# A change to a kernel

A Trainium2 kernel in raw Bass. Each change is traced through the code before it is run; then its result is given, and at the end why.

## The inputs

From the reference program:

~~~python
D_MODEL = 1024
BATCH = 1
SEQ = 512
DEPTH = 1
DEC_BATCH = 8
DEC_SEQ = 4
PAST_LEN = 4096
PAGE_SIZE = 128
N_BRANCH = 4
BRANCH_W = D_MODEL // N_BRANCH
GDN_H = 4
GDN_DK = 64
GDN_DV = BRANCH_W // GDN_H
HG_H = 4
HG_DK = 64
HG_DV = BRANCH_W // HG_H
SSD_H = 8
SSD_P = BRANCH_W // SSD_H
SSD_N = 64
SSD_G = 2
ML_H = 4
ML_DK = 64
ML_DV = BRANCH_W // ML_H
CONV_K = 4
CHUNK = 64
D_FF = -(-8 * D_MODEL // (3 * 256)) * 256
EPS = 1e-6
NEG = -1e30
GDN_CONV_W = 2 * GDN_H * GDN_DK + GDN_H * GDN_DV
SSD_CONV_W = SSD_H * SSD_P + 2 * SSD_G * SSD_N
IN_SPLITS = (GDN_CONV_W, GDN_H * GDN_DV, GDN_H, GDN_H,
             HG_H * HG_DK, HG_H * HG_DK, HG_H * HG_DV, HG_H * HG_DV,
             SSD_H * SSD_P, SSD_CONV_W, SSD_H,
             ML_H * ML_DK, ML_H * ML_DK, ML_H * ML_DV, ML_H * ML_DV, ML_H, ML_H,
             N_BRANCH * D_MODEL)
kernel_name = 'hybrid_gdn_hgrn2_ssd_mlstm_step'
~~~

The reference program's inputs, by name, type and shape:

~~~text
x_prompt: float32 [1, 512, 1024]
x_sample: float32 [8, 4, 1024]
c_prompt: float32 [1, 1024]
c_sample: float32 [8, 1024]
state_gdn: float32 [1, 8, 4, 64, 64]
state_gdn_conv: float32 [1, 8, 3, 768]
state_hgrn: float32 [1, 8, 4, 64, 64]
state_ssd: float32 [1, 8, 8, 64, 32]
state_ssd_conv: float32 [1, 8, 3, 512]
state_mlstm_c: float32 [1, 8, 4, 64, 64]
state_mlstm_n: float32 [1, 8, 4, 64]
state_mlstm_m: float32 [1, 8, 4]
ada_w: float32 [1, 1024, 6144]
ada_b: float32 [1, 6144]
norm1_w: float32 [1, 1024]
norm2_w: float32 [1, 1024]
w_in: float32 [1, 1024, 7960]
gdn_conv_w: float32 [1, 4, 768]
gdn_conv_b: float32 [1, 768]
gdn_a_log: float32 [1, 4]
gdn_dt_bias: float32 [1, 4]
gdn_norm_w: float32 [1, 64]
hg_lb_logits: float32 [1, 256]
hg_norm_w: float32 [1, 64]
ssd_conv_w: float32 [1, 4, 512]
ssd_conv_b: float32 [1, 512]
ssd_a_log: float32 [1, 8]
ssd_dt_bias: float32 [1, 8]
ssd_d: float32 [1, 8]
ssd_norm_w: float32 [1, 256]
ml_b_i: float32 [1, 4]
ml_b_f: float32 [1, 4]
ml_norm_w: float32 [1, 64]
w_branch: float32 [1, 4, 256, 1024]
w_out: float32 [1, 1024, 1024]
ffn_w_in: float32 [1, 1024, 5632]
ffn_w_out: float32 [1, 2816, 1024]
final_norm_w: float32 [1024]
~~~

## The kernel

This version passes the check below. Parts that the changes do not touch are left out, as marked.

~~~python
from contextlib import ExitStack
import numpy as np
import concourse.bass as bass
from concourse import mybir
F32 = mybir.dt.float32
F32R = mybir.dt.float32r
U32 = mybir.dt.uint32
ALU = mybir.AluOpType
ACT = mybir.ActivationFunctionType
AX = mybir.AxisListType
P = 128
D = 1024
KD = D // P
T = 512
B0, C0, SCR = 5120, 8704, 11264
NB, ND = 8, 4
# ... lines 17 to 22 stand in the diff
DK = 64
EPS = 1e-6
BIG = 1e30
R = 4
SLOT = 2048
MIX_ORDER = [0, 1, 2, 9, 10, 4, 5, 6, 11, 12, 13]
# ... lines 29 to 33 left out
GQ, GK, GV, GZ, HQ, HF, HI, HG, SZ, SX, SB, SC, MQ, MK, MV, MO = 0, 2, 4, 6, 8, 10, 12, 14, 16, 18, 20, 21, 22, 24, 26, 28
BR = [GV, GV + 1, HI, HI + 1, SX, SX + 1, MV, MV + 1]
CONV_G, CONV_S = [0, 1, 2, 3, 4, 5], [18, 19, 20, 21]
R_G, R_S, R_M, NR, R_I, R_B = 4, 32, 64, 96, 96, 100
T_G, T_S, T_M, NCOL = 0, 4, 12, 16
LEVELS = [1, 2, 4, 8, 16, 32]
Y_BANK = [6, 0, 2, 6, 0]
# ... lines 41 to 46 stand in the diff
PIECE = KF // 2 * P
M_GATE = len(Z_TILES)
M_WOUT = M_GATE + 4 * KD
M_FFA = M_WOUT + KD
M_FFB = M_FFA + 2 * KF
K_ID, K_B64, K_ONE, K_NEGS, K_RST, K_OWN, K_SGN, K_SUM = 0, 128, 256, 384, 416, 960, 968, 969
# ... lines 53 to 55 left out
def host_constants():
# ... lines 57 to 67 left out
    c[:NS, K_NEGS:K_NEGS + NS] = np.where((m <= l) & (m // ND == l // ND), 0, -BIG)
    reset = np.ones(TA)
    reset[0:T:DK] = 0
    reset[T::ND] = 0
    c[:, K_RST:K_RST + TA] = reset
    c[:NS, K_OWN:K_OWN + NB] = i[:NS, None] // ND == np.arange(NB)
# ... lines 74 to 76 left out
class Chain:
    def __init__(self, sem, stages):
        self.sem, self.stages = sem, stages
        self.at = {(t, name): n for n, (t, name, _) in enumerate(stages)}
    def begin(self, eng, t, name):
        n = self.at[(t, name)]
        if n:
            eng.wait_ge(self.sem, n)
    def after(self, eng, t, name):
        eng.wait_ge(self.sem, self.at[(t, name)] + 1)
# ... lines 87 to 210 left out
def shared_order(chains):
    free = {"pe": 0.0, "dve": 0.0, "act": 0.0}
    at = {c: 0 for c in chains}
# ... lines 214 to 221 left out
    while unit < UNITS or any(at[c] < len(chains[c]) for c in chains):
# ... lines 223 to 240 left out
        if split < (EARLY if late is None else len(mix_tiles)):
            e, side = stage_ // 2, stage_ % 2
            need = ("hi", split, e) if side else ("half", split - (1 if split == len(mix_tiles) - 1 else 2), e)
            if need in when:
                eng = "dve" if side else "act"
                start = max(free[eng], when[need], late if split >= EARLY else 0.0)
                if best is None or start <= best[0]:
                    best = (start, "x", split, ("lo" if side else "hi") + str(e), eng)
        if unit < UNITS:
# ... lines 250 to 254 left out
            if kind == "mix":
                needs.append(("lo", v, part_ // 2))
# ... lines 257 to 300 left out
def trunk(nc, A, O):
    ctx = ExitStack()
    with ctx:
        ctx.enter_context(nc.allow_non_contiguous_dma(reason="state vectors, a few KB"))
        def sb(name, shape):
            return ctx.enter_context(nc.sbuf_tensor(name, shape, F32))
        def sem(name):
            return ctx.enter_context(nc.semaphore(name))
        ps = ctx.enter_context(nc.psum_tensor("ps", [P, 8, 512], F32))
# ... lines 310 to 322 left out
        pair_buf = (Er, Vr)
# ... lines 324 to 326 left out
        S_h = sb("S_h", [P, 2, DK])
        S_s = sb("S_s", [P, 4, 32])
        S_cn = sb("S_cn", [P, 2, 2, DK])
        S_c, S_n = S_cn[:, 0], S_cn[:, 1]
        Q_n = sb("Q_n", [P, 2, NB])
        eG = sb("eG", [P, 2, NB])
# ... lines 333 to 347 stand in the diff
        ada_rows = part(4744, 2048)
        cT = part(C0 - 256, KD * 32).rearrange("p (k b) -> p k b", b=32)
        xT0 = part(0, KD * TA).rearrange("p (k n) -> p k n", n=TA)
        xT = xT0
        Q_s, Q_g, Q_h, Q_c = (pj[:, f:f + 2, :].rearrange("k a n -> k (a n)")[:, 0:1024].rearrange("k (p b v) -> k p b v", p=2, b=NB)
                              for f in (SZ, GZ, HG, SB))
        wx_hi = ctx.enter_context(nc.sbuf_tensor("wx_hi", [P, 2, 512], F32R))
        vrow = part(4488, 2 * P).rearrange("p (a c) -> p a c", a=2)
        wsm = part(C0, KD * P).rearrange("p (k r) -> p k r", k=KD)
        wsm_lo, wsm_hi = (scr_parts[:, at:at + KD * P].rearrange("p (k r) -> p k r", k=KD) for at in (C0, C0 + KD * P))
# ... lines 358 to 367 left out
        s_acc, s_spad, s_tail, s_hist = part(B0, 1088), part(B0 + 1088, 224), part(B0 + 1312, 512), part(B0 + 2720, 512)
        hD, hQ, hQK, hEf = (part(C0 + 512 * n, 512) for n in range(4))
        hKdV = part(C0 + 1024, 1024)
        S_h1, S_h2, S_h3 = (part(C0 + 2048 + P * n, P).rearrange("k (p v) -> k p v", p=2) for n in range(3))
        hKdV_s = part(C0 + 2048, 512)
# ... lines 373 to 379 stand in the diff
            return (b[:, n % R, :].rearrange("p (k c) -> p k c", k=KD)[:, 4 * e:4 * e + 4, c * P:(c + 1) * P] for b in (ring, ring_parts))
        last_tile = 2 * len(MIX_ORDER) - 1
        def mix_hi(i, e):
            b = wx_hi[:, e, :] if i % 2 == 0 or i == last_tile else pj_parts[:, MO + e, 0:512]
# ... lines 384 to 390 stand in the diff
        rms = [[Er[:, :], Vr[:, :]]] + [[pj[:, f, :], pj[:, f + 1, :]] for f in (0, 2, 8)]
        gates = [pj[:, f, :] for f in GBUF] + [Er[:, :], Vr[:, :]]
        def piece(m):
            if m < M_GATE:
                n, e = first["z"] + m // 2, m % 2
                return n, ring[:, n % R, :].rearrange("p (k c) -> p k c", k=KD)[:, :, e * P:(e + 1) * P]
            if m < M_WOUT:
                n, e = first["gate"] + (m - M_GATE) // 2, m % 2
                return n, ring[:, n % R, :].rearrange("p (k e c) -> p k e c", k=KD, e=2)[:, :, e, :]
            if m < M_FFA:
                n, e = first["wout"] + (m - M_WOUT) // 2, m % 2
                return n, ring[:, n % R, :].rearrange("p (k c) -> p k c", k=KD)[:, :, e * P:(e + 1) * P]
            if m < M_FFB:
                n, e = first["ffa"] + (m - M_FFA) // 2, m % 2
                return n, ring[:, n % R, :].rearrange("p (k e c) -> p k e c", k=KD, e=2)[:, :, e, :]
            n = first["ffb"] + m - M_FFB
            return n, ring[:, n % R, 0:PIECE].rearrange("p (k c) -> p k c", c=P)
        def parts(m):
            n = KD if m < M_FFB else KF // 2
# ... lines 410 to 418 left out
        d_cst, d_vec, d_x, d_c, d_wsm, d_row, d_hist, d_st = (sem(n) for n in
            ("d_cst", "d_vec", "d_x", "d_c", "d_wsm", "d_row", "d_hist", "d_st"))
        d_q = {n: sem(f"d_q_{n}") for n in ("gdn", "hgrn", "ssd", "mlstm")}
        d_wb = [sem("d_wb0"), sem("d_wb1")]
        d_xout, d_xin = sem("d_xout"), sem("d_xin")
        d_tail_g, d_tail_s = sem("d_tail_g"), sem("d_tail_s")
# ... lines 425 to 430 stand in the diff
        z_ready, rows_out = sem("z_ready"), sem("rows_out")
        q_out = {n: sem(f"q_out_{n}") for n in ("ssd", "gdn", "hgrn", "mlstm")}
        x_split_hi, x_split, x_half = sem("x_split_hi"), sem("x_split"), sem("x_half")
        h_split_hi, h_split = sem("h_split_hi"), sem("h_split")
        rms_ready, branch_ready = sem("rms_ready"), sem("branch_ready")
        merged = sem("merged")
        squared, summed = sem("squared"), sem("summed")
        y_ready, y_done, y_act, y_dve = (sem(n) for n in ("y_ready", "y_done", "y_act", "y_dve"))
        w_in_slot = [sem(f"w_in_slot{n}") for n in range(R)]
        w_used = sem("w_used")
        d_ada = [sem(f"d_ada{n}") for n in range(4)]
        x_turned, x_copied, x_squared, x_summed, turned = (sem(n) for n in ("x_turned", "x_copied", "x_squared", "x_summed", "turned"))
        zeroed, c_clear = sem("zeroed"), sem("c_clear")
        x_done, x_read = sem("x_done"), sem("x_read")
        tile_read = sem("tile_read")
        lin_done, lin_read = sem("lin_done"), sem("lin_read")
        stored = sem("stored")
        pre_s, gdn_s, hgrn_s, rest_s, mid_s = sem("pre"), sem("gdn"), sem("hgrn"), sem("rest"), sem("mid")
# ... lines 449 to 451 left out
        gdn = Chain(gdn_s, [s for t in (PRE, *PAIRS) for s in gdn_stages(t)])
        hgrn = Chain(hgrn_s, [s for t in (PRE, *PAIRS) for s in hgrn_stages(t)])
# ... lines 454 to 462 left out
        first, n = {}, 0
# ... lines 464 to 480 left out
        def landed(eng, slot, n):
            if isinstance(n, int):
# ... lines 483 to 485 left out
        block = ctx.enter_context(nc.Block())
        @block.sync
        def _(sp):
# ... lines 489 to 495 left out
            def load(kind, slot, idx):
                full = ring[:, slot, :]
                if kind in ("ada1", "ada2", "mixer", "z", "wout"):
# ... lines 499 to 503 left out
                    dst = full.rearrange("p (k c) -> p k c", k=KD)
                    for h in range(2):
                        sp.dma_start(dst[:, 4 * h:4 * h + 4, :], src[:, 4 * h:4 * h + 4, bass.ds(c0, 256)]).then_inc(w_in_slot[slot], 16)
                elif kind == "gate":
                    dst = full.rearrange("p (k e c) -> p k e c", k=KD, e=2)
                    for e in range(2):
                        c0 = C_GATE + (2 * (idx % 2) + e) * D + idx // 2 * P
                        sp.dma_start(dst[:, :, e, :], kp("w_in")[:, :, c0:c0 + P]).then_inc(w_in_slot[slot], 16)
                elif kind == "ffa":
                    dst = full.rearrange("p (k e c) -> p k e c", k=KD, e=2)
                    for e in range(2):
                        sp.dma_start(dst[:, :, e, :], kp("ffn_w_in")[:, :, bass.ds(idx * P + e * FF, P)]).then_inc(w_in_slot[slot], 16)
                else:
                    dst = full[:, 0:11 * P].rearrange("p (k c) -> p k c", c=P)
                    e, d = idx
                    for k0, k1 in ((0, 6), (6, 11)):
                        sp.dma_start(dst[:, k0:k1, :], kp("ffn_w_out")[:, 11 * e + k0:11 * e + k1, bass.ds(d * P, P)]).then_inc(w_in_slot[slot], 16)
# ... lines 521 to 537 left out
            def ada_apart(idx):
                dst = ada_piece(pj, idx).rearrange("p (k c) -> p k c", k=KD)
                for h in range(2):
                    sp.dma_start(dst[:, 4 * h:4 * h + 4, :], kp("ada_w")[:, 4 * h:4 * h + 4, bass.ds(ADA_ORDER[idx] * 256, 256)]).then_inc(d_ada[idx - R], 16)
# ... lines 542 to 561 left out
            def store(dst, src):
                sp.dma_start(dst, src).then_inc(stored, 16)
# ... lines 564 to 568 left out
            def qheads(dst, S, name):
                for p in range(2):
                    for q in range(2):
                        sp.dma_start(dst[:, 2 * p + q].rearrange("b k v -> k b v"), S[q * DK:(q + 1) * DK, p]).then_inc(q_out[name], 16)
            for n in range(R + 2, len(loads)):
# ... lines 574 to 580 left out
                if n == SSD_OUT:
                    rest.after(sp, NT, "s_statec")
                    for p in range(2):
                        for q in range(2):
                            sp.dma_start(Q_c[q * DK:(q + 1) * DK, p], A["state_mlstm_c"][0, :, 2 * p + q].rearrange("b k v -> k b v")).then_inc(d_q["mlstm"], 16)
                    for g in range(2):
                        for j in range(4):
                            sp.dma_start(O[13][0, :, 4 * g + j].rearrange("b n v -> n b v"), Qs(Q_s)[g * DK:(g + 1) * DK, j]).then_inc(q_out["ssd"], 16)
# ... lines 589 to 601 left out
                if n == 10:
                    for p in range(2):
                        for q in range(2):
# ... lines 605 to 607 left out
                            sp.dma_start(Q_n[at, p, :], A["state_mlstm_n"][0, :, h].rearrange("b k -> k b")).then_inc(d_q["mlstm"], 16)
# ... lines 609 to 646 left out
            for idx in range(R):
                sp.wait_ge(w_split, M_GATE + 2 * (counts["gate"] - R + idx) + 2)
# ... lines 649 to 651 left out
            for idx in range(R):
                sp.wait_ge(w_split, M_WOUT + 2 * idx + 2)
                load("ffa", slot_of("ffa", idx), idx)
            with sp.Fori(0, 4) as i:
                for r in range(R):
                    sp.wait_ge(w_split, i * (2 * R) + (M_FFA + 2 * r + 2))
                    load("ffa", slot_of("ffa", r), i * R + (R + r))
            for idx in range(5 * R, counts["ffa"]):
                sp.wait_ge(w_split, M_FFA + 2 * (idx - R) + 2)
                load("ffa", slot_of("ffa", idx), idx)
            for idx in range(R):
                sp.wait_ge(w_split, M_FFB - 2 * (R - idx) + 2)
                load("ffb", slot_of("ffb", idx), (idx % 2, idx // 2))
            with sp.Fori(0, 3) as i:
                for r in range(R):
                    sp.wait_ge(w_split, i * R + (M_FFB + r + 1))
# ... lines 668 to 674 left out
            for name, n in (("ssd", 8), ("gdn", 4), ("hgrn", 4), ("mlstm", 4)):
                sp.wait_ge(q_out[name], 16 * n)
# ... lines 677 to 679 left out
        def _(pool):
# ... lines 681 to 696 left out
        def _(pe):
            def mm(out, lhsT, rhs, start=True, stop=True):
                return pe.matmul(out, lhsT, rhs, start=start, stop=stop, skip_group_check=True)
# ... lines 700 to 757 left out
            def three(out, wh, wl, hi, lo, start, stop):
                mm(out, wh, hi, start, False)
                mm(out, wl, hi, False, False)
                return mm(out, wh, lo, False, stop)
# ... lines 762 to 1163 left out
            def rest_pe():
# ... lines 1165 to 1185 left out
                for t in range(NT + 1):
# ... lines 1187 to 1244 left out
                    for b in range(NB):
                        for j in range(4):
                            for g in range(2):
                                last = mm(ps[32 * j:32 * j + 32, 2 + g, ND * b:ND * b + ND], Qs(Q_s)[half(g), j, b, :],
                                          qs[half(g), j, ND * b:ND * b + ND], False, b == NB - 1)
# ... lines 1250 to 1259 left out
                for t in range(NT + 1):
                    w = P if t < NT else NS
                    c = slice(t * P, t * P + w)
# ... lines 1263 to 1294 left out
                    else:
                        rest.begin(pe, t, "m_out")
                        pe.wait_ge(d_q["mlstm"], 128)
# ... lines 1298 to 1300 left out
                        outputs(t, 2, on, v(bD), S_n, Q_n[:, :, :].unsqueeze(3).to_broadcast([P, 2, NB, DK]), f(bQ), 256).then_inc(rest_s, 1)
# ... lines 1302 to 1314 left out
                                      cst[0:NS, K_OWN:K_OWN + NB])
                        last.then_inc(rest_s, 1)
                        yield
            gens = {"g": gdn_pe(), "h": hgrn_pe(), "s": rest_pe()}
            for chain, t, name, engine in order:
                if engine == "pe" and chain == "x":
# ... lines 1321 to 1326 stand in the diff
                n = len(hi)
# ... lines 1328 to 1341 stand in the diff
                        pe.wait_ge(gate_read, k - 1)
                    product(k, 2 * (k % 2), *h_parts)
                if 2 <= k < 6:
                    n = k - 2
                    mid.begin(pe, 0, f"o_ss{n}")
                    for f in range(2):
                        for h in range(2):
                            last = mm(ps[:, 4 + 2 * f + h, 0:HN], ones if n == 2 else b64, rms[n][f][:, h * HN:(h + 1) * HN])
                    last.then_inc(mid_s, 1)
                if k >= M_GATE + LAG:
                    j = k - M_GATE - LAG
# ... lines 1353 to 1357 left out
                    if j >= 2:
                        pe.wait_ge(lin_read, j - 1)
                    for h in range(2):
                        for kk in range(2):
                            last = mm(ps[:, 4 + 2 * (j % 2) + h, 0:HN], wb_slot[d % 2][:, 2 * n + kk, :],
                                      pj[:, BR[2 * n + kk], h * HN:(h + 1) * HN], kk == 0, kk == 1)
                    last.then_inc(lin_done, 1)
            pe.drain().then_inc(mid_s, 1)
            mid.begin(pe, 0, "ss2")
# ... lines 1367 to 1373 stand in the diff
            pe.drain().then_inc(mid_s, 1)
            mid.begin(pe, 0, "ffa")
            pe.wait_ge(act_split, KD + 1)
            def ffa(idx, par):
                later = not isinstance(idx, int) or idx >= 2
                if later:
                    pe.wait_ge(tile_read, idx + (tiles_before["ffa"] - 1))
                product(M_FFA, 2 * par, *h_parts, at=idx * 2 + M_FFA)
                if later:
                    pe.wait_ge(lin_read, idx + (4 * KD - 1))
                product(M_FFA + 1, 4 + 2 * par, *h_parts, at=idx * 2 + (M_FFA + 1))
            pe.wait_ge(w_split, M_FFA + 2)
            for k in range(KD):
# ... lines 1387 to 1395 stand in the diff
            with pe.Fori(0, KF // 2 - 1) as i:
                for r in range(2):
                    ffa(i * 2 + (2 + r), r)
            pe.drain().then_inc(mid_s, 1)
            def ffb(d, par, kind):
                if kind == "later":
# ... lines 1402 to 1408 stand in the diff
                ffb(d, d, "first" if d == 0 else "second")
                if d:
                    sum_squares(d - 1, KD)
            for d in range(2, KD):
                ffb(d, d % 2, "later")
                sum_squares(d - 1, KD)
            def turn(t, bank, k0=0):
                w = P if t < NT else NS
                for k in range(k0, KD):
                    if t == 0:
                        pe.wait_ge(y_ready, k + 1)
                    last = tr(ps[0:w, bank + k // 4, (k % 4) * P:(k % 4 + 1) * P], xT[:, k, t * P:t * P + w])
# ... lines 1421 to 1424 left out
            pe.wait_ge(tile_read, tiles_before["ffb"] + KD)
# ... lines 1426 to 1437 left out
        def _(act):
            pre.begin(act, 0, "silc")
            act.wait_ge(d_c, 32)
            act.activation(ctok(pj)[0:NB + 1, :], ctok(pj)[0:NB + 1, :], ACT.Silu).then_inc(pre_s, 1)
            def ada_out(b):
                act.wait_ge(w_used, 2 * b + 2)
                act.activation(ada_rows[:, ADA_CHUNK[b] * P:ADA_CHUNK[b] * P + 512], ps[:, (2, 3, 6, 7)[b], :], ACT.Copy).then_inc(rows_out, 1)
            for d in range(KD):
# ... lines 1446 to 1448 left out
                act.activation(xT0[:, d, 0:T], ps[:, 6 * (d % 2), :], ACT.Copy)
                act.activation(xT0[:, d, T:TA], ps[:, 6 * (d % 2) + 1, 0:NS], ACT.Copy)
# ... lines 1451 to 1453 left out
            def rsqrt(chain, name, dst, src, scale):
                chain.begin(act, 0, name)
                act.wait_ge(zeroed, 2)
                act.activation(dst, src, ACT.Ln, scale=scale, bias=colp[:, 3:4])
                act.drain()
                act.activation(dst, dst, ACT.Exp, scale=-0.5)
                act.drain().then_inc(chain.sem, 1)
            two = lambda b: b.rearrange("p (h n) -> p h n", h=2)
            def weights_high(i, e):
                raw, _ = mix_weights(i, e)
# ... lines 1464 to 1470 left out
                act.activation(mix_hi(i, e), raw, ACT.Copy).then_inc(x_split_hi, 1)
            act.wait_ge(x_summed, 1)
            rsqrt(pre, "rs1", two(rstd[:, :]), ps[:, 4:6, 0:HN], 1.0 / D)
# ... lines 1474 to 1476 left out
            for k in range(KD):
                if k % 4 == 0:
                    act.wait_ge(normed, tile_count(k) - 1)
                    act.activation(h_hi[:, k:k + 4, T:TA], hT[:, k:k + 4, T:TA], ACT.Copy).then_inc(h_split_hi, 1)
                act.wait_ge(normed, tile_count(k))
                act.activation(h_hi[:, k, 0:T], hT[:, k, 0:T], ACT.Identity, bias=mod[:, k, 0:1]).then_inc(h_split_hi, 1)
# ... lines 1483 to 1486 left out
            def read_group(g):
# ... lines 1488 to 1490 left out
                if kind == "mix":
                    f, h = 2 * MIX_ORDER[v // 2] + v % 2, part_ % 2
                    if f == SZ:
                        act.wait_ge(q_out["ssd"], 128)
                    act.activation(pj[:, f, h * HN:(h + 1) * HN], ps[:, h, 0:HN], ACT.Copy).then_inc(x_read, 1)
                elif kind == "ada":
                    act.activation(rstd[:, 0:512], ps[:, 0, :], ACT.Copy).then_inc(x_read, 1)
                else:
                    c0 = 16 + 4 * v
                    act.activation(mod[:, c0:c0 + 4, :].rearrange("p c b -> p (c b)"), ps[:, 1, 0:36], ACT.Copy).then_inc(x_read, 1)
            def gdn_act():
                for n, f in enumerate(CONV_G):
                    gdn.begin(act, PRE, f"g_silu{n}")
                    act.activation(pj[:, f, :], g_acc[:, 544 * (n % 2):544 * (n % 2 + 1)], ACT.Silu).then_inc(gdn_s, 1)
# ... lines 1505 to 1512 left out
                for t in PAIRS:
# ... lines 1514 to 1518 left out
                    act.activation(gT[0:w, 0:n4], ps[0:w, 4, 0:n4], ACT.Copy).then_inc(gdn_s, 1)
                    yield
                    for n in levels_of(t)[1:]:
                        gdn.begin(act, t, f"g_xc{n}")
                        act.activation(gX[0:w, 0:n4], ps[0:w, 4, 0:n4], ACT.Copy).then_inc(gdn_s, 1)
                        yield
                    gdn.begin(act, t, "g_skc")
                    if t < NT:
                        act.activation(g_w[:, 0:256], ps[:, 4, P:P + 256], ACT.Copy)
                        act.activation(g_sk.rearrange("k (j b x) -> k b j x", j=2, b=2),
                                       ps[:, 4:6, :].rearrange("k b (a x) -> k b a x", x=P)[:, :, 0:4:3, :], ACT.Copy)
                        act.drain().then_inc(gdn_s, 1)
                    else:
                        act.activation(g_sk[:, 0:2 * w], ps[:, 4, 0:2 * w], ACT.Copy).then_inc(gdn_s, 1)
                    yield
            def hgrn_act():
# ... lines 1535 to 1543 left out
                for m in range(2):
                    act.activation(kg[:, m, :], pj[:, HF + m, :], ACT.Sigmoid, scale=-1.0)
                for m in range(2):
                    act.activation(pj[:, HQ + m, :], pj[:, HQ + m, :], ACT.Silu)
# ... lines 1548 to 1570 left out
            def rest_act():
                rest.begin(act, PRE, "s_whi")
                act.wait_ge(d_wsm, 80)
                act.activation(wsm_hi, wsm, ACT.Copy).then_inc(rest_s, 1)
# ... lines 1575 to 1577 left out
                z, e, ln = (rowbuf(scr, n) for n in range(3))
                act.activation(two(Vr[0:32, :]), ps[R_I:P, 2:4, 0:HN], ACT.Sigmoid)
# ... lines 1580 to 1589 left out
                act.activation(RK(scr), RK(scr), ACT.Exp)
# ... lines 1591 to 1593 left out
                for n, f in enumerate(CONV_S):
                    rest.begin(act, PRE, f"s_silu{n}")
                    act.activation(pj[:, f, :], s_acc[:, 544 * (n % 2):544 * (n % 2 + 1)], ACT.Silu).then_inc(rest_s, 1)
# ... lines 1597 to 1611 left out
            def high(m, at=None, n_at=None):
                n, src = piece(m)
                landed(act, n % R, n if n_at is None else n_at)
                if m >= 2:
                    act.wait_ge(w_done, (m if at is None else at) + (-1))
                hi, _ = parts(m)
                act.activation(hi, src, ACT.Copy).then_inc(w_split_hi, 1)
            rest.after(act, NT, "m_normc")
            high(0)
            hgrn.after(act, PAIRS[-1], "h_outc1")
            high(1)
# ... lines 1623 to 1634 stand in the diff
            for z in (SZ, SZ + 1):
                act.activation(pj[:, z, :], pj[:, z, :], ACT.Silu).then_inc(z_ready, 1)
            act.drain()
            for z in (MO, MO + 1):
                act.activation(pj[:, z, :], pj[:, z, :], ACT.Sigmoid).then_inc(z_ready, 1)
            for m in range(M_GATE + 2):
                n = m - 2
                high(m + 2)
                if m < M_GATE:
                    z_out(m)
                else:
                    gate_out(m - M_GATE)
                if n >= 0:
                    mid.begin(act, 0, f"o_rs{n}")
                    for f in range(2):
                        act.activation(two(rms[n][f]), ps[:, 4 + 2 * f:6 + 2 * f, 0:HN], ACT.Ln,
# ... lines 1651 to 1656 left out
            high(M_GATE + 4)
            gate_out(2)
            for z in (GZ, GZ + 1, HG, HG + 1):
                act.activation(pj[:, z, :], pj[:, z, :], ACT.Silu).then_inc(z_ready, 1)
            for k in range(3, 4 * KD):
                if k == GBUF.index(SB):
                    act.wait_ge(q_out["mlstm"], 64)
                if k == len(GBUF):
                    act.wait_ge(branch_ready, 1)
                high(M_GATE + k + 2)
                gate_out(k)
                if k >= LAG + 4 and (k - LAG) % 4 == 0 and k < 4 * KD - 3:
                    merged_high((k - LAG) // 4 - 1)
            for d in range((4 * KD - 4 - LAG) // 4, 6):
# ... lines 1671 to 1674 left out
            for j in range(KD):
                high(M_WOUT + j + 2)
            rsqrt(mid, "rs2", two(rstd[:, :]), ps[:, 4:6, 0:HN], 1.0 / D)
            act.wait_ge(normed, KD + 3)
            act.activation(h_hi[:, :, T:TA], hT[:, :, T:TA], ACT.Copy).then_inc(high_done, 1)
            for k in range(KD):
                act.wait_ge(normed, KD + k + 4)
                act.activation(h_hi[:, k, 0:T], hT[:, k, 0:T], ACT.Identity, bias=mod[:, 24 + k, 0:1]).then_inc(high_done, 1)
            def ff_act(i, r, last=False):
                e = r % 2
                m = M_FFA + 2 * ((r + 1) % R) if not last else M_FFB
                for q in range(2):
                    at = i * 2 + (M_FFA + 2 + q)
                    high(m + q, at=at, n_at=i + (first["ffa"] + 1) if not last else None)
# ... lines 1689 to 1695 stand in the diff
            ff_act(KF - 2, 0)
            for k in range(8):
                act.activation(f_hi[k], pj[:, 8 + k, :], ACT.Copy).then_inc(act_hi, 1)
            ff_act(KF - 1, 1, last=True)
            mid.after(act, 0, "ffac")
            for k in range(8, KF):
                act.activation(f_hi[k], pj[:, 8 + k, :], ACT.Copy).then_inc(act_hi, 1)
            with act.Fori(0, 3) as i:
                for r in range(R):
                    high(M_FFB + (2 + r) % R, at=i * R + (M_FFB + 2 + r), n_at=i * R + (first["ffb"] + 2 + r))
            for q in range(2):
                high(M_FFB + 14 + q)
            rsqrt(mid, "rs3", two(rstd[:, :]), ps[:, 4:6, 0:HN], 1.0 / D)
# ... lines 1709 to 1714 left out
        def _(dve):
            MUL, ADD, SUB = ALU.mult, ALU.add, ALU.subtract
            def tt(out, a, b, op):
                r = dve.tensor_tensor(out, a, b, op)
                dve.drain()
                return r
# ... lines 1721 to 1732 left out
            def done(chain):
                dve.drain().then_inc(chain.sem, 1)
# ... lines 1735 to 1744 left out
            for d in range(KD):
                dve.wait_ge(x_copied, d + 1)
                dve.tensor_tensor(hT[:, d, :], xT0[:, d, :], xT0[:, d, :], MUL).then_inc(x_squared, 1)
            def ada_bias(c0, c1):
                return vt[:, V_ADAB + c0:V_ADAB + c1].unsqueeze(2).to_broadcast([P, c1 - c0, 9])
            def first_modulation(k0):
                for c in (k0, KD + k0):
                    tt(mod[:, c:c + 4, :], ps[:, 2 + k0 // 4, c * 9:(c + 4) * 9].rearrange("p (c b) -> p c b", b=9), ada_bias(c, c + 4), ADD)
                coefficients(V_N1, 0, k0, k0 + 4)
            def coefficients(w0, c0, a=0, b=KD):
                ts(coef[:, a:b, :], mod[:, c0 + KD + a:c0 + KD + b, :], 1.0, None, ADD)
                tt(coef[:, a:b, :], coef[:, a:b, :], vt[:, w0 + a:w0 + b].unsqueeze(2).to_broadcast([P, b - a, 9]), MUL)
            def normalise_samples(x, c0, a=0, b=KD):
                hs = hT[:, a:b, T:TA]
                h4 = hs.rearrange("p k (b t) -> p k b t", t=ND)
                tt(hs, x[:, a:b, T:TA], rstd[:, T:TA].unsqueeze(1).to_broadcast([P, b - a, NS]), MUL)
                tt(h4, h4, coef[:, a:b, 1:9].unsqueeze(3).to_broadcast([P, b - a, NB, ND]), MUL)
                dve.tensor_tensor(h4, h4, mod[:, c0 + a:c0 + b, 1:9].unsqueeze(3).to_broadcast([P, b - a, NB, ND]), ADD)
            def normalise(x, k):
                dve.scalar_tensor_tensor(out=hT[:, k, 0:T], in0=x[:, k, 0:T], scalar=coef[:, k, 0:1], in1=rstd[:, 0:T],
                                         op0=MUL, op1=MUL).then_inc(normed, 1)
            def weights_low(i, e):
                raw, lo = mix_weights(i, e)
                dve.wait_ge(x_split_hi, 2 * i + e + 1)
                dve.tensor_tensor(lo, raw, mix_hi(i, e).bitcast(F32), SUB).then_inc(x_split, 1)
# ... lines 1770 to 1773 left out
            for k0 in (0, 4):
# ... lines 1775 to 1781 left out
                dve.tensor_tensor(h_lo[:, k0:k0 + 4, T:TA], hT[:, k0:k0 + 4, T:TA], h_hi[:, k0:k0 + 4, T:TA].bitcast(F32), SUB).then_inc(h_split, 1)
                for k in range(k0, k0 + 4):
# ... lines 1784 to 1786 left out
                    dve.scalar_tensor_tensor(out=h_lo[:, k, 0:T], in0=hT[:, k, 0:T], scalar=mod[:, k, 0:1],
                                             in1=h_hi[:, k, 0:T].bitcast(F32), op0=ADD, op1=SUB).then_inc(h_split, 1)
# ... lines 1789 to 1807 left out
            two = lambda b: b.rearrange("p (h n) -> p h n", h=2)
# ... lines 1809 to 1964 left out
            def decays(t, w, D, bank, row, chain):
# ... lines 1966 to 1971 left out
                dve.tensor_tensor(D4, D4, neg(t).unsqueeze(1).to_broadcast([w, 4, l]), ADD).then_inc(chain.sem, 1)
# ... lines 1973 to 2053 left out
            def gdn_dve():
                yield from gdn_pre()
                for t in PAIRS:
# ... lines 2057 to 2085 left out
                    dve.tensor_tensor(D_, D_, neg(t).unsqueeze(1).to_broadcast([P, 8, DK]), ADD).then_inc(gdn_s, 1)
# ... lines 2087 to 2217 left out
            def rest_dve():
                yield from rest_pre()
                for t in range(NT + 1):
# ... lines 2221 to 2279 left out
                    for j in range(4):
                        grow(Qs(Q_s)[:, j], eR[:, j, :].unsqueeze(2).to_broadcast([P, NB, 32]),
# ... lines 2282 to 2284 left out
                for t in range(NT + 1):
                    w = P if t < NT else NS
                    c = slice(t * P, t * P + w)
# ... lines 2288 to 2312 left out
                    if t < NT:
                        for b, (S, S_next) in enumerate(((S_cn, S_cn1), (S_cn1, S_cn))):
# ... lines 2315 to 2319 left out
                            if b == 1:
                                for at, dst in ((0, pj[:, MV:MV + 2, c]), (P, f(den))):
                                    dve.tensor_copy(dst.rearrange("k p (b l) -> k b p l", b=2),
# ... lines 2323 to 2334 left out
                    tt(den[:, 0:2 * w], den[:, 0:2 * w], ps[:, 2, 0:2 * w], ALU.max)
                    dve.reciprocal(den[:, 0:2 * w], den[:, 0:2 * w])
                    dve.drain()
                    tt(pj[:, MV:MV + 2, c], pj[:, MV:MV + 2, c], f(den), MUL)
# ... lines 2339 to 2342 left out
                    if t == NT:
                        rest.begin(dve, t, "m_statec")
                        grow(Q_c[:, :, :, :], eR[:, 0:2, :].unsqueeze(3).to_broadcast([P, 2, NB, DK]),
# ... lines 2346 to 2361 left out
            rest.after(dve, NT, "m_normc")
            dve.wait_ge(x_read, GROUPS)
            tt(mod[:, 16:48, :], mod[:, 16:48, :], ada_bias(16, 48), ADD)
            done(mid)
            def low(m, at=None):
                _, src = piece(m)
# ... lines 2368 to 2375 stand in the diff
                if n == 2:
                    dve.wait_ge(z_ready, 2)
                for f in range(2):
                    o = pj[:, BR[2 * n + f], :]
                    if n == 2:
# ... lines 2381 to 2386 stand in the diff
                dve.wait_ge(rms_ready, n + 1)
                for f in range(2):
# ... lines 2389 to 2394 stand in the diff
                if n != 2:
                    dve.wait_ge(z_ready, (6, 8, 2, 4)[n])
                    for f in range(2):
# ... lines 2398 to 2410 stand in the diff
                lift = ps[:, 4 + 2 * (k % 2):6 + 2 * (k % 2), 0:HN]
                gate_t = two(gates[k % len(gates)])
                out = merged_t(pj, k // 4)
                if k % 4 == 0:
                    dve.tensor_tensor(two(out), gate_t, lift, MUL).then_inc(lin_read, 1)
                    dve.drain()
                else:
                    dve.tensor_tensor(two(Rr[:, :]), gate_t, lift, MUL).then_inc(lin_read, 1)
# ... lines 2419 to 2426 left out
            done(mid)
            merged_low(6)
            merged_low(7)
            dve.wait_ge(d_xin, 16)
            def residual(pieces, d, c0):
# ... lines 2432 to 2442 stand in the diff
                if n + d >= 2:
                    dve.wait_ge(summed, n + d - 1)
                dve.tensor_tensor(pair_buf[d % 2][:, :], xT[:, d, :], xT[:, d, :], MUL).then_inc(squared, 1)
            for d in range(KD):
                low(M_WOUT + d + 2)
                residual(M_WOUT + d + 1, d, 16)
# ... lines 2449 to 2451 left out
            normalise_samples(xT, 24)
            dve.drain().then_inc(normed, 1)
            normalise(xT, 0)
            dve.wait_ge(high_done, 1)
            dve.tensor_tensor(h_lo[:, :, T:TA], hT[:, :, T:TA], h_hi[:, :, T:TA].bitcast(F32), SUB).then_inc(act_split, 1)
            for k in range(KD):
                if k + 1 < KD:
                    normalise(xT, k + 1)
                dve.wait_ge(high_done, k + 2)
                dve.scalar_tensor_tensor(out=h_lo[:, k, 0:T], in0=hT[:, k, 0:T], scalar=mod[:, 24 + k, 0:1],
                                         in1=h_hi[:, k, 0:T].bitcast(F32), op0=ADD, op1=SUB).then_inc(act_split, 1)
# ... lines 2463 to 2474 stand in the diff
            def ff_low(k):
                dve.wait_ge(act_hi, KD + k + 1)
                dve.tensor_tensor(f_lo[k], pj[:, 8 + k, :], f_hi[k].bitcast(F32), SUB).then_inc(act_split, 1)
            ff_dve(KF - 2, 0)
            for k in range(8):
                ff_low(k)
            ff_dve(KF - 1, 1, last=True)
            mid.begin(dve, 0, "ffac")
            done(mid)
            for k in range(8, KF):
                ff_low(k)
            for d in range(KD):
                if d < KD - 1:
                    low(M_FFB + 2 * d + 2)
                    low(M_FFB + 2 * d + 3)
                residual(M_FFB + 2 * d + 2, d, 40)
                square(d, KD)
                dve.drain()
                dve.tensor_scalar(xT[:, d, :], xT[:, d, :], vt[:, V_NF + d:V_NF + d + 1], None, MUL).then_inc(y_ready, 1)
# ... lines 2494 to 2506 left out
    at = NT * D + 2 * D + (idx - R) * SLOT
# ... lines 2508 to 2516 left out
def rowbuf(scr, n):
    return scr[0:NR, B0 + 544 * n:B0 + 544 * (n + 1)]
def RS(scr):
    return rowbuf(scr, 1)
def RK(scr):
    return rowbuf(scr, 0)
def RN(scr):
    return rowbuf(scr, 3)
def Qs(Q):
    return Q[:, :, :, :].rearrange("k p b v -> k (p b v)").rearrange("k (j b v) -> k j b v", j=4, b=NB)
def merged_t(pj, d):
    return pj[:, MERGED[d], :]
# ... lines 2529 to 2536 left out
_OUTS = [(1, T, D), (NB, ND, D)] + _state_shapes(1) + _state_shapes(NB)
def kernel(**inputs):
# ... lines 2539 to 2542 left out
    for name in _INS + ["const"]:
        a = host_constants() if name == "const" else np.ascontiguousarray(inputs[name])
        arrays[f"in_{name}_dram"] = a
        args[name] = nc.dram_tensor(f"in_{name}_dram", a.shape, mybir.dt.from_np(a.dtype), kind="ExternalInput").ap()
    outs = [nc.dram_tensor(f"out_{i}_dram", shape, F32, kind="ExternalOutput").ap() for i, shape in enumerate(_OUTS)]
# ... lines 2548 to 2550 left out
~~~

## The check

Each version is built for the chip and then run in the instruction-level simulator with its race detector on. The run must end, and the outputs must be finite and agree with the reference within bounds. A version can fail by a data race, a semaphore race, a deadlock, NaN or inf, wrong values, a read of memory that it has not written, or a refusal by the build. The simulator fills memory that was never written with NaN and refuses most reads of bytes that still belong to an earlier tile.

## Change 1, to the kernel above

~~~diff
--- before.py
+++ after.py
@@ -17,6 +17,9 @@
 NS = NB * ND
 TA = T + NS
 HN = TA // 2
+NA = 256
+NBK = TA - NA
+NPJ, H_LO, H_HI = 46, 30, 38
 NT = T // P
 FF = 2816
 KF = FF // P
@@ -41,6 +44,7 @@
 SSD_OUT, GDN_OUT, HGRN_OUT = 23, 28, 32
 ADA_ORDER = [0, 1, 4, 5, 2, 3, 6, 7]
 MERGED, MERGED_HI = [0, 1, 2, 3, 6, 7, 8, 9], [14, 15, 16, 17, 28, 29, 4, 5]
+F_HI = list(range(8)) + list(range(H_HI, H_HI + 8)) + list(range(H_LO, H_LO + KF - 16))
 GBUF = [10, 11, 24, 25, 20, 21]
 Z_TILES = [2 * g + c for g in Z_ORDER for c in range(2)]
 LAG = 8
@@ -333,15 +337,15 @@
         eH = sb("eH", [P, 2, NB])
         eR = sb("eR", [P, 4, NB])
         twice = [("ring", [P, R, SLOT]),
-                 ("hT", [P, KD, TA]),
-                 ("pj", [P, 30, TA]),
-                 ("scr", [P, SCR]),
-                 ("high", [P, KD, TA])]
+                 ("pj", [P, NPJ, TA]),
+                 ("scr", [P, SCR])]
         guards = [nc.sbuf_tensor(name, shape, F32) for name, shape in twice]
-        ring, hT, pj, scr, _ = (g.__enter__() for g in guards)
+        ring, pj, scr = (g.__enter__() for g in guards)
         for g in reversed(guards):
             g.__exit__(None, None, None)
-        ring_parts, hT_parts, pj_parts, scr_parts, h_hi = (ctx.enter_context(nc.sbuf_tensor(name + "_parts", shape, F32R)) for name, shape in twice)
+        ring_parts, pj_parts, scr_parts = (ctx.enter_context(nc.sbuf_tensor(name + "_parts", shape, F32R)) for name, shape in twice)
+        hT = pj[:, H_LO:H_LO + KD, :]
+        h_lo, h_hi = (pj_parts[:, at:at + KD, :] for at in (H_LO, H_HI))
         x_out = nc.dram_tensor("x_scratch", [P, KD * TA], F32, kind="Internal").ap()
         def part(at, n):
             return scr[:, at:at + n]
@@ -373,7 +377,6 @@
         hKd, hV = hKdV_s[:, 0:256], hKdV_s[:, 256:512]
         h_Ue = part(C0, 2048)
         hrow2 = part(C0 + 1600, 512)
-        h_lo = hT_parts[:, :, :]
         w_hi, w_lo = ([scr_parts[:, B0 + (2 * e + q) * PIECE:B0 + (2 * e + q + 1) * PIECE] for e in range(2)] for q in range(2))
         def mix_weights(i, e):
             n, c = load_of[("mixer", i // 2)], i % 2
@@ -384,7 +387,7 @@
             return b.rearrange("p (k c) -> p k c", c=P)
         m_hi = [pj_parts[:, f, :] for f in MERGED_HI]
         m_lo = [pj_parts[:, f, :] for f in MERGED]
-        f_hi = [pj_parts[:, i, :] for i in range(8)] + [h_hi[:, i, :] for i in range(8)] + [h_lo[:, i, :] for i in range(KF - 16)]
+        f_hi = [pj_parts[:, i, :] for i in F_HI]
         f_lo = [pj_parts[:, 8 + i, :] for i in range(KF)]
         wb_slot = [kg[:, :, :].rearrange("p a n -> p (a n)")[:, 0:KD * P].rearrange("p (n c) -> p n c", c=P),
                    pj[:, 22:24, :].rearrange("p a n -> p (a n)")[:, 0:KD * P].rearrange("p (n c) -> p n c", c=P)]
@@ -425,6 +428,7 @@
         w_split_hi, w_split = sem("w_split_hi"), sem("w_split")
         w_done = sem("w_done")
         gate_read = sem("gate_read")
+        summed_a = sem("summed_a")
         act_hi, act_split = sem("act_hi"), sem("act_split")
         normed = sem("normed")
         high_done = sem("high_done")
@@ -1321,6 +1325,15 @@
                     unit_part(t, int(name[-1]))
                 elif engine == "pe":
                     next(gens[chain])
+            def five(bank, wh, wl, hi, lo, start, stop):
+                step = abs(hi - lo)
+                both = pj_parts[:, min(hi, lo):max(hi, lo) + 1:step, 0:NA]
+                a, b = ps[:, bank, :], ps[:, bank + 1, 0:NBK]
+                mm(a.rearrange("p (t n) -> p t n", t=2), wh, both, start, False)
+                mm(b, wh, pj_parts[:, hi, NA:TA], start, False)
+                mm(b, wh, pj_parts[:, lo, NA:TA], False, False)
+                mm(a[:, 0:NA], wl, pj_parts[:, hi, 0:NA], False, stop)
+                return mm(b, wl, pj_parts[:, hi, NA:TA], False, stop)
             def product(m, bank, hi, lo, start=True, stop=True, at=None, tiles_split=None, tiles=act_split):
                 pe.wait_ge(w_split, (m if at is None else at) + 1)
                 wh, wl = parts(m)
@@ -1328,14 +1341,9 @@
                 for k in range(n):
                     if tiles_split is not None:
                         pe.wait_ge(tiles, tiles_split + k + 1)
-                    for h in range(2):
-                        c = slice(h * HN, (h + 1) * HN)
-                        o = ps[:, bank + h, 0:HN]
-                        mm(o, wh[:, k, :], hi[k][:, c], start and k == 0, False)
-                        mm(o, wl[:, k, :], hi[k][:, c], False, False)
-                        last = mm(o, wh[:, k, :], lo[k][:, c], False, stop and k == n - 1)
+                    last = five(bank, wh[:, k, :], wl[:, k, :], hi[k], lo[k], start and k == 0, stop and k == n - 1)
                 last.then_inc(w_done, 1)
-            h_parts = [h_hi[:, k, :] for k in range(KD)], [h_lo[:, k, :] for k in range(KD)]
+            h_parts = list(range(H_HI, H_HI + KD)), list(range(H_LO, H_LO + KD))
             for k in range(M_WOUT + LAG):
                 if k < M_WOUT:
                     if k >= 2:
@@ -1367,7 +1375,7 @@
             for j in range(KD):
                 if j >= 2:
                     pe.wait_ge(tile_read, tiles_before["wout"] + j - 1)
-                product(M_WOUT + j, 2 * (j % 2), m_hi, m_lo, tiles_split=0 if j == 0 else None)
+                product(M_WOUT + j, 2 * (j % 2), MERGED_HI, MERGED, tiles_split=0 if j == 0 else None)
                 if j:
                     sum_squares(j - 1, 0)
             sum_squares(KD - 1, 0)
@@ -1387,9 +1395,7 @@
                 pe.wait_ge(act_split, KD + 2 + k)
                 for e in range(2):
                     wh, wl = parts(M_FFA + e)
-                    for h in range(2):
-                        c = slice(h * HN, (h + 1) * HN)
-                        last = three(ps[:, 4 * e + h, 0:HN], wh[:, k, :], wl[:, k, :], h_hi[:, k, c], h_lo[:, k, c], k == 0, k == KD - 1)
+                    last = five(4 * e, wh[:, k, :], wl[:, k, :], H_HI + k, H_LO + k, k == 0, k == KD - 1)
                     if k == KD - 1:
                         last.then_inc(w_done, 1)
             ffa(1, 1)
@@ -1402,7 +1408,7 @@
                     pe.wait_ge(tile_read, d + (tiles_before["ffb"] - 1))
                 for e in range(2):
                     c = slice(11 * e, 11 * e + 11)
-                    product(M_FFB + e, 2 * par, f_hi[c], f_lo[c], e == 0, e == 1, at=d * 2 + (M_FFB + e),
+                    product(M_FFB + e, 2 * par, F_HI[c], range(8, 8 + KF)[c], e == 0, e == 1, at=d * 2 + (M_FFB + e),
                             tiles_split=2 * KD + 1 + 11 * e if kind == "first" else None)
             for d in range(2):
                 pe.wait_ge(tile_read, tiles_before["ffb"] + (d - 1))
@@ -1623,12 +1629,16 @@
             def z_out(m):
                 act.wait_ge(w_done, m + 1)
                 act.wait_ge(q_out[("gdn", "hgrn")[m // 2]], 64)
-                act.activation(two(pj[:, Z_TILES[m], :]), ps[:, 2 * (m % 2):2 * (m % 2) + 2, 0:HN], ACT.Copy).then_inc(gate_read, 1)
+                act.wait_ge(summed_a, m + 1)
+                act.activation(pj[:, Z_TILES[m], NA:TA], ps[:, 2 * (m % 2) + 1, 0:NBK], ACT.Copy).then_inc(gate_read, 1)
             def gate_out(k):
+                g = gates[k % len(gates)]
                 act.wait_ge(w_done, M_GATE + k + 1)
                 if k >= len(gates):
                     act.wait_ge(lin_read, k - len(gates) + 1)
-                act.activation(two(gates[k % len(gates)]), ps[:, 2 * (k % 2):2 * (k % 2) + 2, 0:HN], ACT.Sigmoid).then_inc(gate_read, 1)
+                act.activation(g[:, NA:TA], ps[:, 2 * (k % 2) + 1, 0:NBK], ACT.Sigmoid)
+                act.wait_ge(summed_a, M_GATE + k + 1)
+                act.activation(g[:, 0:NA], g[:, 0:NA], ACT.Sigmoid).then_inc(gate_read, 1)
             def merged_high(d):
                 act.wait_ge(merged, d + 1)
                 act.activation(m_hi[d], merged_t(pj, d), ACT.Copy).then_inc(act_hi, 1)
@@ -1689,7 +1699,9 @@
                     if q == 0:
                         act.wait_ge(w_done, i * 2 + (M_FFA + 1))
                         act.wait_ge(lin_read, i + (4 * KD - 1))
-                        act.activation(two(pair_buf[e][:, :]), ps[:, 2 * e:2 * e + 2, 0:HN], ACT.Silu).then_inc(tile_read, 1)
+                        act.activation(pair_buf[e][:, NA:TA], ps[:, 2 * e + 1, 0:NBK], ACT.Silu)
+                        act.wait_ge(summed_a, i + (M_WOUT + 1))
+                        act.activation(pair_buf[e][:, 0:NA], pair_buf[e][:, 0:NA], ACT.Silu).then_inc(tile_read, 1)
             with act.Fori(0, KF // R) as i:
                 for r in range(R):
                     ff_act(i * R + r, r)
@@ -2368,8 +2380,18 @@
                 hi, lo = parts(m)
                 dve.wait_ge(w_split_hi, (m if at is None else at) + 1)
                 dve.tensor_tensor(lo, src, hi.bitcast(F32), SUB).then_inc(w_split, 1)
-            for m in range(3):
+            def first_sum(m):
+                dve.wait_ge(w_done, m + 1)
+                if m < M_GATE:
+                    dve.wait_ge(q_out[("gdn", "hgrn")[m // 2]], 64)
+                dst = pj[:, Z_TILES[m], 0:NA] if m < M_GATE else gates[(m - M_GATE) % len(gates)][:, 0:NA]
+                both_halves(dst, 2 * (m % 2)).then_inc(summed_a, 1)
+            def both_halves(dst, bank):
+                return dve.tensor_tensor(dst, ps[:, bank, 0:NA], ps[:, bank, NA:2 * NA], ADD)
+            for m in range(2):
                 low(m)
+            first_sum(0)
+            low(2)
             for n in range(4):
                 gate_t = (GZ, HG, SZ, MO)[n]
                 mid.begin(dve, 0, f"o_sq{n}")
@@ -2381,6 +2403,7 @@
                         tt(o, o, pj[:, gate_t + f, :], MUL)
                     dve.tensor_tensor(rms[n][f], o, o, MUL)
                 done(mid)
+                first_sum(n + 1)
                 low(n + 3)
             for n in range(4):
                 gate_t = (GZ, HG, SZ, MO)[n]
@@ -2389,6 +2412,7 @@
                     o = pj[:, BR[2 * n + f], :]
                     wn = (V_GN, V_HN, V_SN + f, V_MN)[n]
                     stt(o, o, vt[:, wn:wn + 1], rms[n][f], MUL, MUL)
+                first_sum(n + 5)
                 low(n + 7)
             for n in range(4):
                 gate_t = (GZ, HG, SZ, MO)[n]
@@ -2398,13 +2422,15 @@
                         o = pj[:, BR[2 * n + f], :]
                         tt(o, o, pj[:, gate_t + f, :], MUL)
                 dve.drain().then_inc(branch_ready, 1)
-            low(11)
-            low(12)
+            for m in (11, 12):
+                first_sum(m - 2)
+                low(m)
             def merged_low(d):
                 dve.wait_ge(act_hi, d + 1)
                 dve.tensor_tensor(m_lo[d], merged_t(pj, d), m_hi[d].bitcast(F32), SUB).then_inc(act_split, 1)
             for k in range(4 * KD):
                 if M_GATE + k + LAG + 1 < M_WOUT + 2:
+                    first_sum(M_GATE + k + LAG - 1)
                     low(M_GATE + k + LAG + 1)
                 dve.wait_ge(lin_done, k + 1)
                 dve.wait_ge(gate_read, M_GATE + k + 1)
@@ -2432,11 +2458,12 @@
                 par = d % 2
                 dve.wait_ge(w_done, pieces)
                 gt = mod[:, c0 + d, :]
-                n1 = T - HN
-                dve.scalar_tensor_tensor(out=xT[:, d, 0:HN], in0=ps[:, 2 * par, 0:HN], scalar=gt[:, 0:1], in1=xT[:, d, 0:HN], op0=MUL, op1=ADD)
-                dve.scalar_tensor_tensor(out=xT[:, d, HN:T], in0=ps[:, 2 * par + 1, 0:n1], scalar=gt[:, 0:1], in1=xT[:, d, HN:T], op0=MUL, op1=ADD)
+                n1 = T - NA
                 m = Rr[:, 0:NS].rearrange("p (b t) -> p b t", t=ND)
-                tt(m, ps[:, 2 * par + 1, n1:HN].rearrange("p (b t) -> p b t", t=ND), gt[:, 1:9].unsqueeze(2).to_broadcast([P, NB, ND]), MUL)
+                dve.scalar_tensor_tensor(out=xT[:, d, 0:NA], in0=ps[:, 2 * par, 0:NA], scalar=gt[:, 0:1], in1=xT[:, d, 0:NA], op0=MUL, op1=ADD)
+                tt(m, ps[:, 2 * par + 1, n1:NBK].rearrange("p (b t) -> p b t", t=ND), gt[:, 1:9].unsqueeze(2).to_broadcast([P, NB, ND]), MUL)
+                dve.scalar_tensor_tensor(out=xT[:, d, 0:NA], in0=ps[:, 2 * par, NA:2 * NA], scalar=gt[:, 0:1], in1=xT[:, d, 0:NA], op0=MUL, op1=ADD)
+                dve.scalar_tensor_tensor(out=xT[:, d, NA:T], in0=ps[:, 2 * par + 1, 0:n1], scalar=gt[:, 0:1], in1=xT[:, d, NA:T], op0=MUL, op1=ADD)
                 dve.tensor_tensor(xT[:, d, T:TA], xT[:, d, T:TA], Rr[:, 0:NS], ADD)
                 dve.drain().then_inc(tile_read, 1)
             def square(d, n):
@@ -2463,12 +2490,18 @@
             def ff_dve(i, r, last=False):
                 e = r % 2
                 m = M_FFA + 2 * ((r + 1) % R) if not last else M_FFB
+                out = pj[:, 8 + i, :] if isinstance(i, int) else pj[:, bass.ds(i + 8, 1), :].rearrange("p o n -> p (o n)")
+                dve.wait_ge(w_done, i * 2 + (M_FFA + 1))
+                both_halves(pair_buf[e][:, 0:NA], 2 * e).then_inc(summed_a, 1)
                 low(m, at=i * 2 + (M_FFA + 2))
+                dve.wait_ge(w_done, i * 2 + (M_FFA + 2))
+                both_halves(out[:, 0:NA], 4 + 2 * e)
                 low(m + 1, at=i * 2 + (M_FFA + 3))
                 dve.wait_ge(tile_read, i + (tiles_before["ffa"] + 1))
-                dve.wait_ge(w_done, i * 2 + (M_FFA + 2))
-                out = pj[:, 8 + i, :] if isinstance(i, int) else pj[:, bass.ds(i + 8, 1), :].rearrange("p o n -> p (o n)")
-                dve.tensor_tensor(two(out), two(pair_buf[e][:, :]), ps[:, 4 + 2 * e:6 + 2 * e, 0:HN], MUL).then_inc(lin_read, 1)
+                dve.drain()
+                dve.tensor_tensor(out[:, 0:NA], out[:, 0:NA], pair_buf[e][:, 0:NA], MUL)
+                dve.tensor_tensor(out[:, NA:TA], pair_buf[e][:, NA:TA], ps[:, 5 + 2 * e, 0:NBK], MUL)
+                dve.drain().then_inc(lin_read, 1)
             with dve.Fori(0, KF // R) as i:
                 for r in range(R):
                     ff_dve(i * R + r, r)
~~~

### Trace

1. The diff in order.
 - Constants: NA=256, NBK=544-256=288, NPJ=46, H_LO=30, H_HI=38. F_HI holds 0..7, 38..45, 30..35.
 - SBUF: `hT` and `high` (8 tiles each) fold into `pj`, which grows 30 -> 46. `h_lo` and `h_hi` become views, and `f_hi` uses F_HI.
 - Semaphore `summed_a` is new.
 - PE: `five` replaces six matmuls in `product` and in the first FFN piece. Bank b holds two 256-column halves and bank b+1 holds 288 columns.
 - ACT: `z_out`, `gate_out` and `ff_act` read only bank b+1 and wait on `summed_a`.
 - DVE: `first_sum` and `both_halves` add the halves of bank b into pj, gate or pair buffers. They are interleaved with `low`.
 - `residual` is split at NA and adds the two halves in turn. `ff_dve` is split likewise.

2. Space: 30+8+8 = 46 tiles of 544 floats, so the total is unchanged. The last index is 45, inside NPJ. This closes.

3. Operands of `five`. For h parts at k=0, hi=38 and lo=30, so the slice is 30:39:8, two tiles. For k=7 it is 37:46:8. For merged d=6, hi=4 and lo=8, slice 4:9:4. For F_HI at k=21, hi=35 and lo=29, so step=6 and the slice is 29:36:6. All give two tiles. When lo is the smaller index, half 0 is wh*lo and half 1 is wh*hi; `wl*hi` goes to half 0. The sum of the halves is order-free. Output is 512 fp32, exactly one bank.

4. Accumulation flags. In bank b the start matmul covers all 512 columns, and later ones find the bits set. In bank b+1 the first write has start and the next two do not. For ffb with e=1, start=False throughout and the bits remain from e=0. This closes.

5. `both_halves`: `dve.tensor_tensor(dst, ps[:, bank, 0:NA], ps[:, bank, NA:2 * NA], ADD)`. Is it legal? Both tensor inputs are in PSUM. The Trainium skill's PSUM page says a VectorE instruction may take at most one tensor input from PSUM; given two, the second reads as zeros with no error. On that rule half 1 is lost. For h parts half 1 is wh*hi, the dominant term, so columns 0..255 of every gate would be wrong. This is a real fault against the chip. No build refusal is stated, so it would surface as wrong values at the final comparison.

6. PSUM reuse. Product k rewrites banks 2*(k%2) after `pe.wait_ge(gate_read, k - 1)`. `gate_read` number m+1 comes from ACT after `summed_a >= m+1`, so both the DVE and ACT reads are complete. While ACT reads bank b+1, DVE reads bank b, so the banks differ. In the FFN, `tile_read` follows `summed_a >= i + (M_WOUT+1)`. The count before FFN is one per piece below M_WOUT, so value M_WOUT+1 is i=0's sum. The second product's banks are released by a drained `lin_read`. These close.

7. Coverage of `summed_a`. `first_sum` is called for 0, then 1..4, then 5..8, then 9 and 10. The last loop calls M_GATE+k+7, starting at 11 with M_GATE=4 (z pieces are indexed by `("gdn","hgrn")[m // 2]`). Its bound k+9 < 34 gives k up to 24, hence gate 31. All of 0..35 are summed once.

8. Gate buffer reuse. `gates` has 6+2=8 entries. At merge trip k the sum goes to gate k+7, buffer (k-1)%8. That buffer was read by DVE at trip k-1. At k=0 it is gate 7, Vr, last used as rms[0] before this. Gates 5 and 6 (m=9,10) come after the second loop. Nothing live is overwritten by a merge.

9. First use of the gate buffers: does another agent still hold them? GBUF = [10,11,24,25,20,21]. Gate 4 is pj[20] (SB) and gate 5 is pj[21]. `Q_c` is a view of the first 1024 floats of pj[20:22], and it goes to DRAM by DMA under `q_out["mlstm"]`. ACT guards this: `if k == GBUF.index(SB): act.wait_ge(q_out["mlstm"], 64)`, that is at k=4, before it writes pj[20].
 The new writer is DVE: `first_sum(n + 5)` at n=3 is m=8, dst = gates[4][:, 0:256] = pj[20] columns 0..255, bytes of Q_c. Its waits are `w_done >= 9` and, only `if m < M_GATE`, a `q_out` of gdn or hgrn. There is no mlstm wait.

10. Does `w_done >= 9` carry the order? Product 8 needs `gate_read >= 7`, which is `gate_out(2)`, and w_split 9, which needs `high(8)`. ACT issues `high(M_GATE + 4)`, which is high(8), and `gate_out(2)` before the k loop. The mlstm wait sits at k=4, before high(10). So neither route passes it. DVE's earlier waits in that stretch include `mid`, `rms_ready`, `w_split_hi` and `w_done`, at earlier values. The printed SP lines have the mlstm `q_out` wait only at the tail. The `Q_c` store and its neighbours are left out, but SP issuing a later load does not by itself show that an earlier store finished reading. Gate 5 (m=9) is next: ACT's high(9) is issued at k=3, also before the wait, and product 9 needs `gate_read >= 8`, from gate_out(3). So this route does not pass the mlstm wait either. The suspicion stands as a DMA read of pj[20:22] against a DVE write.

11. Z tiles: GZ and HG hold Q_g and Q_h. `first_sum` waits `q_out` 64 for m<4. This guard exists for z and is missing only for SB.

12. Deadlock test. DVE n=1 does `o_sq1` then `first_sum(2)`. ACT m=2 does `z_out(2)`, needing summed_a 3, before `o_rs0`. If the mid chain places `o_sq1` after `o_rs0`, each waits for the other. If `o_sq1` stands before `o_rs0`, it runs. The stage list is left out, so this stays open.

13. `residual`: the first stt on xT[0:NA] is followed by `tt(m, ...)`, which drains, before the second stt on the same range. Each has one PSUM input. `ff_dve`: `dve.drain()` stands between the halves sum and its multiply. ACT's part of pair_buf is covered by tile_read. These close.

14. `gate_out` on ACT: `g[:, NA:TA]` then `g[:, 0:NA]` after `summed_a`, with no overlap. This closes.

15. Ranking. The missing `q_out["mlstm"]` wait is reached at piece 8, mid-kernel, and no printed line orders it; if no left-out line does either, a race detector meets it before any output comparison. The double PSUM read would show only at the end as wrong values. The chain-order deadlock would come earlier but hangs on unseen lines. The forecast is a data race on pj[20] between the Q_c store and `first_sum(8)`.

Verdict before the run: it fails with a data race (chance of passing: 12 in 100).

### Result

The version was refused by the build.

~~~text
AssertionError: tensor_tensor: in0 and in1 cannot both be in PSUM; an instruction reads at most one non-scalar input from PSUM (copy one to SBUF first)
  line 1726, in trunk: @block.vector
  line 2393, in _: first_sum(0)
  line 2388, in first_sum: both_halves(dst, 2 * (m % 2)).then_inc(summed_a, 1)
  line 2390, in both_halves: return dve.tensor_tensor(dst, ps[:, bank, 0:NA], ps[:, bank, NA:2 * NA], ADD)
~~~

## Trying a fix

Step 5 found it: `both_halves` reads `ps[:, bank, 0:NA]` and `ps[:, bank, NA:2 * NA]` in one `tensor_tensor`, the message's in0 and in1, first reached by `first_sum(0)`. As the message puts it, one half is copied to SBUF first; the patch also supplies step 9's missing mlstm wait and removes step 12's ordering risk.

~~~diff
--- before.py
+++ after.py
@@ -2385,12 +2385,17 @@
                 if m < M_GATE:
                     dve.wait_ge(q_out[("gdn", "hgrn")[m // 2]], 64)
+                if m - M_GATE == GBUF.index(SB):
+                    dve.wait_ge(q_out["mlstm"], 64)
                 dst = pj[:, Z_TILES[m], 0:NA] if m < M_GATE else gates[(m - M_GATE) % len(gates)][:, 0:NA]
                 both_halves(dst, 2 * (m % 2)).then_inc(summed_a, 1)
             def both_halves(dst, bank):
-                return dve.tensor_tensor(dst, ps[:, bank, 0:NA], ps[:, bank, NA:2 * NA], ADD)
+                dve.tensor_copy(dst, ps[:, bank, NA:2 * NA])
+                dve.drain()
+                return dve.tensor_tensor(dst, ps[:, bank, 0:NA], dst, ADD)
             for m in range(2):
                 low(m)
             first_sum(0)
             low(2)
+            first_sum(1)
             for n in range(4):
                 gate_t = (GZ, HG, SZ, MO)[n]
@@ -2404,6 +2409,7 @@
                     dve.tensor_tensor(rms[n][f], o, o, MUL)
                 done(mid)
-                first_sum(n + 1)
                 low(n + 3)
+                if n < 3:
+                    first_sum(n + 2)
             for n in range(4):
                 gate_t = (GZ, HG, SZ, MO)[n]
~~~

The copy and drained in-place add read one PSUM input each, in all three callers. The mlstm wait orders piece 8's write after the `Q_c` store. Sums 0 to 4 keep their order and count, but each now precedes the square whose chain turn could wait on ACT's `z_out` or `gate_out`. The left-out chain order could still deadlock, and the stepped view in `five` is untried; neither looks likely. Chance of passing: 77 in 100.

The patched version passed the check.

The run confirms that the copy and in-place add pass the build and give accepted values; the patched version was not run on a chip. The patch cures the fault and keeps the split accumulation. Its cost is one more copy and one more drain per sum. The mlstm wait and the moved sums were not tested alone. The move rests on a left-out stage order, so step 12's cycle is not proven.

## Why change 1 failed

The rule that decides the case is the limit of one PSUM tensor input for a VectorE instruction, given by the Trainium skill's PSUM page and enforced by the builder. Before the change the matmuls summed all three terms inside PSUM, so no halves had to be added. The printed `tensor_tensor` lines that read `ps` paired it with an SBUF operand, as in `dve.tensor_tensor(two(out), gate_t, lift, MUL)`.

On a chip. The build refuses this version, so no program exists and nothing reaches a chip.

The trace in hindsight. Step 5 found the right line and the right rule, then went wrong at "No build refusal is stated, so it would surface as wrong values". It assumed that a limit described as silent in hardware is not tested by the builder. The operands are plain slices of `ps`, so their memory is known when the instruction is built, and the check names a refusal by the build among the ways to fail. Step 15 inherited the error and ranked a run-time race above an operand fault that needs no run.

The race of steps 9 and 10 was not run. On the printed lines the recount holds: gate 4 is m=8, `pj[20]`, and neither `gate_read` 7 nor `high(8)` passes ACT's `q_out["mlstm"]` wait. The lines that issue the `Q_c` store are left out, so the race is not proven. In the patched version `first_sum` has that wait.

The cycle left open in step 12 was not run either. The patched version calls `first_sum(n + 2)` after `low(n + 3)` for n below 3, so `first_sum(2)` comes before `o_sq1` and no longer waits behind it.

To carry over. When a change gives one VectorE instruction two tensor inputs, count those that lie in PSUM, whether or not they are slices of the same tensor; a pointer scalar does not count. In a `tensor_tensor` two of them are refused when the instruction is built, so this fault ranks ahead of any race or wrong value that needs a run.
